# A change to a kernel

A Trainium2 kernel in raw Bass. Each change is traced through the code before it is run; then its result is given, and at the end why.

## The inputs

From the reference program:

~~~python
D_MODEL = 1024
BATCH = 1
SEQ = 512
DEPTH = 2
N_A_LAYERS = DEPTH // 2
N_B_LAYERS = DEPTH - N_A_LAYERS
HEAD_DIM = 64
EPS = 1e-6
ROPE_THETA = 10000.0
MLSTM_HEADS = 4
MLSTM_DV = (3 * D_MODEL // 4) // MLSTM_HEADS
MLSTM_DQK = MLSTM_DV // 2
MLSTM_QK_W = MLSTM_HEADS * MLSTM_DQK
MLSTM_V_W = MLSTM_HEADS * MLSTM_DV
MLSTM_CHUNK = 64
GATE_SOFTCAP = 15.0
M_INIT = -1e30
SWA_Q_HEADS = (3 * D_MODEL // 4) // HEAD_DIM
SWA_KV_HEADS = 4
SWA_Q_W = SWA_Q_HEADS * HEAD_DIM
SWA_KV_W = SWA_KV_HEADS * HEAD_DIM
SWA_WINDOW = 128
MEM_TOKENS = 256
MEM_HEADS = 4
MEM_HEAD_DIM = (D_MODEL // 4) // MEM_HEADS
MEM_W = MEM_HEADS * MEM_HEAD_DIM
A_IN_W = 2 * MLSTM_QK_W + 2 * MLSTM_V_W + 2 * MLSTM_HEADS + MEM_W
B_IN_W = SWA_Q_W + MEM_W
MIX_W = MLSTM_V_W + MEM_W
D_FF = ((8 * D_MODEL // 3 + 255) // 256) * 256
CHUNK = 64
Q_BLOCK = 128
N_MIXERS = 2
HEAD_DIM_2 = 128
N_MEM = 256
MEM_WIDTH = MEM_HEADS * HEAD_DIM_2
MIX_WIDTH = 2 * D_MODEL
CONV_WIDTH = MIX_WIDTH - MEM_WIDTH
def setup_inputs(seed=0):
    out = dict(first_inputs(seed))
    for name, value in second_inputs(seed + 1).items():
        if name != "x":
            out[name + "_2"] = value
    return out
def setup_inputs(seed=0):
    import zlib
    import numpy as np
    out = dict(_drawn_inputs(seed))
    spreads = {}
    factors = {'sinks_b': 6.921,
     'mem_ln_g_2': 7.032,
     'mem_ln_b_2': 8.0,
     'a_conv_b_2': 8.0,
     'a_ln_g_2': 6.067,
     'a_ln_b_2': 8.0,
     'a_post_b_2': 3.908,
     'b_w_mkv_2': 4.938,
     'b_post_b_2': 5.681}
    for name, (base, spread) in spreads.items():
        noise = np.random.default_rng([zlib.crc32(name.encode()), seed]).standard_normal(out[name].shape)
        drawn = base * np.exp(spread * noise) if base else spread * noise
        out[name] = __import__('jax').numpy.asarray(drawn.astype(out[name].dtype))
    for name, factor in factors.items():
        out[name] = (out[name] * factor).astype(out[name].dtype)
    return out
~~~

## The kernel

This version passes the check below. Parts that the changes do not touch are left out, as marked.

~~~python
import math
from contextlib import contextmanager
import numpy as np
import concourse.bass as bass
from concourse import mybir
F32 = mybir.dt.float32
F32R = mybir.dt.float32r
I32 = mybir.dt.int32
ALU = mybir.AluOpType
ACT = mybir.ActivationFunctionType
AX = mybir.AxisListType
ENG = mybir.EngineType
P = 128
D = 1024
KB = D // P
SEQ = 512
NT = SEQ // P
MEMT = 2
MEM = MEMT * P
EPS = 1e-6
LN_EPS = 1e-5
NEG = -1e30
UNIT = 2048
LH, LQK, LV = 4, 96, 192
# ... lines 25 to 30 left out
SH, SKV, HD = 12, 4, 64
DFF = 2816
FB = DFF // P
CONVW, TAPS = 1536, 31
CB = CONVW // P
AH = 12
IH, IHD = 8, 64
# ... lines 38 to 51 stand in the diff
K_ID, K_ONE = 0, 128
K_BLOCK = 256
K_TRI, K_SWA, K_CAUS, K_INV = K_BLOCK, K_BLOCK + 128, K_BLOCK + 384, K_BLOCK + 896
# ... lines 55 to 79 left out
class Signal:
# ... lines 81 to 84 left out
    def value(self, more=0):
        n = self.n + more
        return n if self.trip is None else self.trip + n
    def now(self, more=0):
        return self.sem, self.value(more)
    def mark(self, ins, by=1):
        ins.then_inc(self.sem, by)
        return self.expect(by)
# ... lines 93 to 96 left out
def loop(nc, trips, engines, per_trip):
    before = {s: s.n for s in Signal.every}
    with nc.Fori(0, trips, engines=engines) as i:
        for s, by in per_trip.items():
            s.trip = i * by
        yield i
    real = {s: s.n - before[s] for s in Signal.every if s.n != before[s]}
    assert real == {s: b for s, b in per_trip.items() if b}, {s.sem.name: b for s, b in real.items()}
    for s, by in per_trip.items():
        s.trip, s.n = None, before[s] + trips * by
def weave(*lists):
    at = [((i + 0.5) / len(steps), n, i) for n, steps in enumerate(lists) for i in range(len(steps))]
    for _, n, i in sorted(at):
        lists[n][i]()
def wait(engine, *tokens):
    for sem, value in tokens:
        if isinstance(value, int) and value <= 0:
            continue
        engine.wait_ge(sem, value)
# ... lines 116 to 122 left out
def build(nc, x_in, mem_in, mem2_in, pos_in, cols_in, rows_in, const_in, weights_in, out):
    pe, act, dve, pool, sp = nc.tensor, nc.scalar, nc.vector, nc.gpsimd, nc.sync
    Signal.every = []
    sig = lambda name: Signal(nc, name)
# ... lines 127 to 132 stand in the diff
    hi, lo = sig("split_hi"), sig("split_lo")
    used = sig("unit_used")
    full = sig("group_full")
    free = [sig(f"bank{b}_read") for b in range(8)]
    A, V, G = sig("act_done"), sig("dve_done"), sig("pool_done")
    n_units = weights_in.shape[0]
    at = [16512]
    def place(name, shape, dtype=F32, offset=None):
        size = 4 * int(np.prod(shape[1:]))
        if offset is None:
            offset, at[0] = at[0], at[0] + (size + 31) // 32 * 32
        return nc.alloc_sbuf_tensor_at(name, shape, dtype, offset=offset)
    const = place("const", [P, N_CONST])
    cols = place("cols", [P, N_COLS])
    row_a = place("row_a", [P, D])
    row_b = place("row_b", [P, D])
# ... lines 149 to 154 stand in the diff
    XH = place("XH", [P, KB, SEQ], F32R)
    XL = place("XL", [P, KB, SEQ], F32R)
    RAW = [place(f"RAW{j}", [P, UNIT]) for j in range(2)]
    WH = [place(f"WH{j}", [P, UNIT], F32R) for j in range(2)]
    WL = [place(f"WL{j}", [P, UNIT], F32R) for j in range(2)]
    big = at[0]
    BIG = (229344 - big) // 32 * 32
    assert BIG >= 2 * FB * SEQ * 4, BIG
    S_buf = [place(f"S{j}", [P, SEQ], offset=x_base + 2048 * j) for j in range(4)]
# ... lines 164 to 166 left out
    scr = place("scr", [P, 2048], offset=x_base + 24576)
    mix_x = place("mix_x", [P, NT, D], offset=x_base)
    HH = place("HH", [P, FB, SEQ], F32R, offset=big)
    HL = place("HL", [P, FB, SEQ], F32R, offset=big + FB * SEQ * 4)
    xn = place("xn", [P, NT, D], offset=big + 73728)
    mix_b = place("mix_b", [P, NT, D], offset=big)
# ... lines 173 to 181 left out
    kv_tok = place("kv_tok", [P, NT, 2 * SKV * HD], offset=big + 16384)
    kT = place("kT", [P, 2, SEQ], offset=big + 24576)
    kT_swapped = place("kT_swapped", [P, 2, SEQ], offset=big + 28672)
    qT = place("qT", [P, KB, SEQ], offset=big + 45184)
# ... lines 186 to 193 stand in the diff
               place("conv_in_1", [P, CH, SEQ + PAD], offset=misc)]
    kv2 = [place("kv2_0", [P, 2048], offset=misc + 13056), place("kv2_1", [P, 2048], offset=misc + 12288)]
    S_mem = [place(f"Sm{j}", [P, MEM], offset=misc + 21248 + 1024 * j) for j in range(4)]
    T_mem = [place(f"Tm{j}", [P, MEM], offset=misc + 25344 + 1024 * j) for j in range(3)]
# ... lines 198 to 217 left out
    bank = [nc.alloc_psum_tensor(f"bank{b}", [P, SEQ], F32) for b in range(8)]
    ring = [0, 0]
    def product_bank():
        b = ring[0] % 4
        ring[0] += 1
        wait(pe, free[b].now())
        return b
    spare = [4, 4]
    def spare_bank():
        b = spare[0] + ring[1] % spare[1]
        ring[1] += 1
        wait(pe, free[b].now())
        return b
    ident = const[:, K_ID:K_ID + P]
# ... lines 232 to 238 stand in the diff
    t_pos = loaded.mark(sp.dma_start(pos[:, :], pos_in), 16)
    mem_tok = [place(f"mem_tok{m}", [P, MEMT, D], offset=big + 57344 + 8192 * m) for m in range(2)]
    for m, src in enumerate((mem_in, mem2_in)):
        loaded.mark(sp.dma_start(mem_tok[m][:, :, :], src[0].rearrange("(t p) d -> p t d", p=P)), 16)
# ... lines 243 to 246 left out
        rows_in[R_GATE:N_ROWS].rearrange("(a n) -> a n", a=1).partition_broadcast(P)), 16)
    def quiet():
        return [s.now() for s in (A, V, G, full, used, lo, *free)]
    def load_row(dst, start, n=D):
        wait(pool, *quiet())
        src = rows_in[start:start + n].rearrange("(a n) -> a n", a=1).partition_broadcast(P)
        return rows.mark(pool.dma_start(dst[:, 0:n], src), 16)
    for j in range(2):
        sp.dma_start(RAW[j][:, :], weights_in[j]).then_inc(raw[j].sem, 16)
    with nc.Fori(1, n_units // 2, engines=[ENG.SP]) as i:
        for j in range(2):
            sp.wait_ge(lo.sem, i * 2 + (j - 1))
            sp.dma_start(RAW[j][:, :], weights_in[i * 2 + j]).then_inc(raw[j].sem, 16)
    rest_by = [dve]
    def low_parts_on(engine):
        rest_by[0] = engine
        wait(engine, lo.now())
    def split_next():
# ... lines 265 to 267 left out
        wait(act, raw[j].expect(16), used.now())
# ... lines 269 to 272 left out
        pe.matmul(ps, ah, bh, start=first, stop=False)
        pe.matmul(ps, ah, bl, start=False, stop=False)
        return pe.matmul(ps, al, bh, start=False, stop=last)
    def unit_steps(n, epilogue, widths=(P, P), first=0):
        state, results, steps = {}, [], []
# ... lines 278 to 280 left out
        def block(c, w, at, kb):
# ... lines 282 to 285 left out
            mm = three_passes(bank[b][0:w, 0:n], WH[j][:, s], WL[j][:, s], XH[:, kb, first:first + n],
# ... lines 287 to 294 left out
        for c, w in enumerate(widths):
            steps += [lambda c=c, w=w, at=at, kb=kb: block(c, w, at, kb) for kb in range(KB)]
            at += w
        steps.append(end)
        return steps
# ... lines 300 to 308 stand in the diff
            wait(pe, (lo.sem, used.value(1)))
            if ready is not None:
                wait(pe, ready[ks[-1]])
            for t in range(tiles):
                if k0 == 0:
                    banks.append(product_bank())
                for kb in ks:
                    th, tl, k = tokens(kb)
                    tt = slice(first + t * P, first + (t + 1) * P)
                    s = slice((kb - k0) * n, (kb - k0 + 1) * n)
                    mm = three_passes(bank[banks[t]][:, 0:n], th[:, k, tt], tl[:, k, tt],
                                      WH[j][:, s], WL[j][:, s], kb == 0, kb == k_blocks - 1)
                if t == tiles - 1:
                    token = used.mark(mm)
                elif end:
                    token = full.mark(mm)
                if end:
                    results.append((banks[t], token))
# ... lines 327 to 332 stand in the diff
    def settle():
        dve.tensor_copy(small[:, 204:205], ident[:, 0:1])
    def inverse_root(v, eps):
        t = V.mark(dve.tensor_scalar(v, v, eps, None, ALU.add))
# ... lines 337 to 339 left out
    def rms_scale(src, tiles, ready, junk=None):
        wait(act, *ready)
        wait(dve, *ready)
        junk = junk or (scr[:, 0:D], scr[:, D:2 * D])
        for t in range(tiles):
            if t % 2:
                A.mark(act.activation(junk[0], src[:, t, :], ACT.Square, scale=1.0 / 32,
                                      accum_out=small[:, t:t + 1]))
            else:
                V.mark(dve.tensor_tensor_reduce(junk[1], src[:, t, :], src[:, t, :], 1.0 / D, 0.0,
                                                ALU.mult, ALU.add, small[:, t:t + 1]))
            wait(act, A.now())
            wait(dve, V.now())
        wait(dve, A.now())
        inverse_root(small[:, 0:tiles], EPS)
    def turn_split(src, tiles, ready, g=None, b=None, first=0):
        n = tiles * P
        wait(pe, *ready)
        for kb in range(KB):
            k = spare_bank()
            for t in range(tiles):
                mm = pe.transpose(bank[k][:, t * P:(t + 1) * P], src[:, t, kb * P:(kb + 1) * P], ident)
            token = full.mark(mm)
            ps = bank[k][:, 0:n]
            high, low = XH[:, kb, first:first + n], XL[:, kb, first:first + n]
            wait(act, token)
            wait(dve, token)
            if b is not None:
                plain = scr2[kb % 2][:, 0:n]
                wait(act, V.now())
                u = A.mark(act.activation(plain, ps, ACT.Identity, scale=col(g, kb), bias=col(b, kb)))
                wait(act, u)
                h = free[k].mark(act.activation(high, plain, ACT.Copy))
                wait(dve, h)
                V.mark(dve.tensor_tensor(low, plain, high.bitcast(F32), ALU.subtract))
            else:
                scale = 1.0 if g is None else col(g, kb)
                h = A.mark(act.activation(high, ps, ACT.Copy, scale=scale))
                wait(dve, h)
                free[k].mark(dve.scalar_tensor_tensor(out=low, in0=ps, scalar=scale, in1=high.bitcast(F32),
# ... lines 380 to 404 stand in the diff
        return {s: per[s.sem.name] for s in Signal.every if s.sem.name in per}
    def weights_per_trip(units, more):
        per = {hi: units, lo: units, used: units, raw[0]: 8 * units, raw[1]: 8 * units}
# ... lines 408 to 422 stand in the diff
            yield [(stage, step - d) for stage, d in reversed(list(zip(stages, delays))) if 0 <= step - d < count]
    def pipeline(jobs, stages, delays=(0, 2, 3, 4)):
        spare[:] = [0, 8]
        for step in staggered(len(jobs), stages, delays):
# ... lines 427 to 430 left out
    def turn_probabilities(i, width, ready):
        wait(pe, ready)
        k = spare_bank()
        for c in range(width // P):
            mm = pe.transpose(bank[k][:, c * P:(c + 1) * P], scratch[0][i % len(scratch[0])][:, c * P:(c + 1) * P], ident)
        token = full.mark(mm)
        wait(act, token)
        return free[k].mark(act.activation(scratch[1][i % len(scratch[1])][:, 0:width], bank[k][:, 0:width], ACT.Copy))
    def softmax(i, k, width, scale, token, mask=None, sink=None):
        S = scratch[0][i % len(scratch[0])][:, 0:width]
        ps = bank[k][:, 0:width]
# ... lines 442 to 459 left out
    def reciprocal_of_sum(i, ready, sink=False, width=0):
        wait(dve, ready)
        if sink:
            wait(dve, V.mark(dve.tensor_tensor(stat(2, i), stat(2, i), stat(3, i), ALU.add)))
        v = V.mark(dve.reciprocal(stat(4, i), stat(2, i)))
        if width:
            wait(dve, v)
            S = scratch[0][i % len(scratch[0])][:, 0:width]
            v = V.mark(dve.tensor_scalar(S, S, stat(4, i), None, ALU.mult))
        return v
    def memory_first(layer, qb, ready):
        wait(pe, *ready)
# ... lines 472 to 484 left out
        def values(i, job):
# ... lines 486 to 492 left out
            wait(dve, full.mark(mm), recip)
# ... lines 494 to 496 left out
    def memory_keys():
# ... lines 498 to 502 left out
        turn_split(m1, MEMT, [token], g=GC_MEM[0])
        turn_split(m1, MEMT, [], g=GC_MEM[1], first=MEM)
        def keys(dst):
            def epilogue(results):
                for c, (b, token) in enumerate(results):
                    wait(act, token)
                    free[b].mark(act.activation(dst(c), bank[b][:, 0:MEM], ACT.Copy))
            return epilogue
        for layer in range(2):
# ... lines 512 to 518 left out
        turn_split(m2, MEMT, [token], g=GC_LNG, b=GC_LNB)
        for layer in range(2):
# ... lines 521 to 524 left out
            wait(act, *bank_tokens())
            parked.mark(act.dma_start(mem_park[layer], kv[:, :]), 16)
    def fetch_memory(layer):
        wait(pool, parked.now(), *quiet())
        return pooled.mark(pool.dma_start(kv2[layer][:, :], mem_park[layer]), 16)
    def layer_norm_stats(src, t):
        for c in range(2):
            v = V.mark(dve.bn_stats(small[:, 108 + 12 * t + 6 * c:114 + 12 * t + 6 * c], src[:, 512 * c:512 * c + 512]))
        wait(dve, v)
        v = V.mark(dve.bn_aggr(small[:, 100 + 2 * t:102 + 2 * t], small[:, 108 + 12 * t:120 + 12 * t]))
        wait(dve, v)
        inverse_root(small[:, 101 + 2 * t:102 + 2 * t], LN_EPS)
    def mlstm():
        wait(dve, *bank_tokens())
# ... lines 539 to 557 left out
        wait(dve, full.mark(mm))
# ... lines 559 to 564 left out
        for h in range(LH):
            if h:
                wait(dve, full.now())
# ... lines 568 to 574 left out
        for h in range(2 * LH):
# ... lines 576 to 578 left out
            wait(act, full.mark(mm))
            free[k].mark(act.activation(qkT[0:LQK, h, :], bank[k][0:LQK, :], ACT.Copy,
                                        scale=1.0 if h < LH else LQK ** -0.5))
        for c in range(2):
# ... lines 583 to 586 left out
            wait(act, full.mark(mm))
            free[k].mark(act.activation(mqT[:, c, :], bank[k][:, :], ACT.Copy))
        wait(dve, *bank_tokens())
        wait(pe, *bank_tokens())
        jobs = [(t, h) for t in range(NT) for h in range(LH)]
        got = {}
        def scores(i, job):
# ... lines 594 to 599 left out
            wait(dve, full.now())
# ... lines 601 to 624 left out
        def values(i, job):
# ... lines 626 to 629 left out
            for s in range(t + 1):
                mm = pe.matmul(bank[k][:, 0:LV], scratch[1][i % len(scratch[1])][:, s * P:(s + 1) * P],
                               proj[:, s, COL_V + h * LV:COL_V + (h + 1) * LV], start=s == 0, stop=s == t)
            wait(act, full.mark(mm), recip)
            m = free[k].mark(act.activation(mixed[:, t, h * LV:(h + 1) * LV], bank[k][:, 0:LV], ACT.Copy,
                                            scale=stat(4, i)))
        pipeline(jobs, [scores, divide, turn, values])
        wait(act, *bank_tokens())
        for i, (t, h) in enumerate(jobs):
            a = A.mark(act.activation(scr[:, 512:512 + LV], mixed[:, t, h * LV:(h + 1) * LV], ACT.Square,
                                      scale=LV ** -0.5, accum_out=small[:, 64 + i:65 + i]))
            wait(act, a)
        wait(dve, a, rows.now())
        inverse_root(small[:, 64:80], EPS)
        for t in range(NT):
            a = A.mark(act.activation(proj[:, t, COL_O:COL_O + 768], proj[:, t, COL_O:COL_O + 768], ACT.Sigmoid))
            for h in range(LH):
                s = slice(h * LV, (h + 1) * LV)
                v = V.mark(dve.scalar_tensor_tensor(out=mixed[:, t, s], in0=mixed[:, t, s],
                                                    scalar=small[:, 64 + 4 * t + h:65 + 4 * t + h],
# ... lines 650 to 685 left out
    def rotate(buf, heads, ready):
        wait(dve, *ready)
# ... lines 688 to 704 left out
    def sliding():
        rotate(q_tok, SH, bank_tokens())
        wait(pe, V.now(), *bank_tokens())
        for src, blocks, dst in ((q_tok, KB, qT), (kv_tok, 2, kT)):
            for c in range(blocks):
# ... lines 710 to 712 left out
                wait(act, full.mark(mm))
                free[k].mark(act.activation(dst[:, c, :], bank[k][:, :], ACT.Copy))
        wait(pe, *bank_tokens())
        wait(dve, *bank_tokens())
# ... lines 717 to 722 left out
        def scores(i, job):
# ... lines 724 to 729 left out
            mm = pe.matmul(bank[k][:, 0:w], qT[r, h // 2, t * P:(t + 1) * P],
# ... lines 731 to 737 left out
        def values(i, job):
# ... lines 739 to 743 left out
            for c in range(n):
                mm = pe.matmul(bank[k][:, 0:HD], scratch[1][i % len(scratch[1])][:, c * P:(c + 1) * P],
                               kv_tok[:, t - n + 1 + c, 256 + (h // 3) * HD:256 + (h // 3 + 1) * HD],
                               start=c == 0, stop=c == n - 1)
            wait(dve, full.mark(mm), recip)
            free[k].mark(dve.tensor_scalar(mixed[:, t, h * HD:(h + 1) * HD], bank[k][:, 0:HD],
# ... lines 750 to 757 stand in the diff
            for j in range(2):
                def hidden(results):
                    (bg, tg), (bu, tu) = results
                    wait(act, tg, V.now())
                    a = free[bg].mark(act.activation(silu[j], bank[bg][:, :], ACT.Silu))
                    wait(dve, a, tu, A.now())
                    v = free[bu].mark(dve.tensor_tensor(silu[j], silu[j], bank[bu][:, :], ALU.mult))
                    wait(act, v)
                    a = A.mark(act.activation(HH[:, i * 2 + j, :], silu[j], ACT.Copy))
                    wait(dve, a)
# ... lines 768 to 787 stand in the diff
    row = load_row(row_a, R_MIXPOST[0])
    mlstm()
# ... lines 790 to 806 stand in the diff
            for j in range(2):
                unit_features(SEQ, epilogue_of(i * 2 + j))
    def to_feature(dst, first, func=ACT.Copy):
        def of(unit):
            def epilogue(results):
                for c, (b, token) in enumerate(results):
                    wait(act, token)
# ... lines 814 to 847 stand in the diff
            wait(pool, read[i - 4] if i >= 4 else full.now())
            got[i] = G.mark(pool.tensor_copy(q_ring[i % 4][:, :], job["query"]))
        def scores(i, job):
# ... lines 851 to 855 left out
            if job["bias"] is not None:
                S = S_ring[i % len(S_ring)][:, 0:w]
                wait(dve, token)
                wait(dve, job["bias"](S))
# ... lines 860 to 868 left out
        def values(i, job):
# ... lines 870 to 872 left out
            for c in range(n):
                mm = pe.matmul(bank[k][:, 0:P], job["value"](c), T_ring[i % len(T_ring)][:, c * P:(c + 1) * P],
                               start=c == 0, stop=c == n - 1)
            wait(act, full.mark(mm))
            free[k].mark(act.activation(job["out"], bank[k][:, 0:P], ACT.Copy))
        for step in staggered(len(jobs), [stage_query, scores, divide, turn, values], (0, 2, 4, 5, 6)):
# ... lines 879 to 888 left out
    def gate_units(i):
        return unit_steps(SEQ, to_feature(gate, 0, ACT.Silu)(i * 2)) + \
            unit_steps(SEQ, to_feature(gate, 0, ACT.Silu)(i * 2 + 1))
# ... lines 892 to 898 stand in the diff
    unit_features(SEQ, to_feature(Y, AH + 2)(0))
    wait(dve, *quiet())
    for half in conv_in:
        v = V.mark(dve.memset(half[:, :, 0:PAD], 0.0))
    def convolve(out, src, c, n):
        def pair(k):
            for tap in range(k, min(k + 2, TAPS)):
# ... lines 906 to 911 left out
                else:
                    wait(dve, V.now(-1))
                    V.mark(dve.scalar_tensor_tensor(out=acc, in0=src(tap), scalar=w, in1=acc,
                                                    op0=ALU.mult, op1=ALU.add))
        def both():
            wait(dve, V.now())
            V.mark(dve.tensor_tensor(out, out, odd_taps[:, 0:n], ALU.add))
            wait(dve, V.now())
        return [lambda k=k: pair(k) for k in range(0, TAPS, 2)] + [both]
    low_parts_on(pool)
    for half in range(2):
        with loop(nc, CH // 2, everyone, signals(PER_CONV)) as i:
            made = {}
            def glu(j):
                def epilogue(results):
                    (ba, ta), (bg, tg) = results
                    wait(act, tg)
                    a = free[bg].mark(act.activation(silu[j], bank[bg][:, :], ACT.Sigmoid))
                    wait(dve, a, ta)
                    made[j] = free[ba].mark(dve.tensor_tensor(conv_in[half][:, i * 2 + j, PAD:PAD + SEQ], silu[j],
                                                              bank[ba][:, :], ALU.mult))
# ... lines 933 to 940 left out
    wait(pe, *quiet())
    wait(act, V.now())
    wait(pool, *quiet())
    with loop(nc, NT, everyone, signals(PER_GATE3)) as i:
        whole = convolve(Y[:, i + CH, :], lambda k: conv_in[1][:, i, k:k + SEQ], i + CH, SEQ)
        quarters = []
        for j in range(2):
            quarters += convolve(Y[:, CB - 2 + j, bass.ds(i * P, P)],
                                 lambda k, j=j: conv_in[1][:, CH - 2 + j, bass.ds(i * P + k, P)], CB - 2 + j, P)
# ... lines 950 to 965 stand in the diff
        v = V.mark(dve.tensor_tensor(Y[:, c, :], Y[:, c, :], mean, ALU.subtract))
# ... lines 967 to 989 stand in the diff
        def epilogue(results):
            for (dst, w), (b, token) in zip(targets, results):
                wait(act, token)
                free[b].mark(act.activation(dst, bank[b][0:w, :], ACT.Copy))
# ... lines 994 to 998 left out
    wait(pe, *bank_tokens())
    wait(dve, *bank_tokens())
    k = spare_bank()
    for t in range(NT):
        mm = pe.transpose(bank[k][:, t * P:(t + 1) * P], dvT[:, t * P:(t + 1) * P], ident)
    wait(act, full.mark(mm))
    free[k].mark(act.activation(d_val[:, :, :], bank[k][:, :].rearrange("p (t d) -> p t d", t=NT), ACT.Copy))
    k = spare_bank()
    for t in range(NT):
        mm = pe.transpose(bank[k][:, t * IH:(t + 1) * IH], wiT[0:IH, t * P:(t + 1) * P], const[0:IH, K_ID:K_ID + IH])
    wait(dve, full.mark(mm))
# ... lines 1010 to 1012 left out
    for e in (pe, dve, act, pool):
        wait(e, *bank_tokens(), V.now())
# ... lines 1015 to 1053 left out
    for e in (pe, act, dve, pool):
        wait(e, *quiet())
    with loop(nc, AH // 3, everyone, signals(PER_GATE4)) as i:
        jobs = []
        memory = memory_jobs(i, 1)
        for g in range(3):
            h = i * 3 + g
            for t in range(NT):
                w = (t + 1) * P
                def bias(S, h=h, t=t, w=w):
# ... lines 1064 to 1067 left out
                jobs.append({"query": Y[:, h, t * P:(t + 1) * P], "keys": dkT[:, 0:w], "width": w, "bias": bias,
                             "value": lambda c: d_val[:, c, :], "out": Y[:, h, t * P:(t + 1) * P]})
            jobs.append(memory[g])
# ... lines 1071 to 1080 stand in the diff
        flat = block.reshape(P, -1)
        unit = np.zeros((P, UNIT), np.float32)
        unit[:, :flat.shape[1]] = flat
        units.append(unit)
    def rows_of(w):
        return w.reshape(-1, P, w.shape[1]).transpose(1, 0, 2)
    def token_chunks(w, n, per_unit=4):
        r = rows_of(w)
        for c in range(0, w.shape[1], n):
            for k in range(0, r.shape[1], per_unit):
                add(r[:, k:k + per_unit, c:c + n])
    def feature_blocks(w, pairs):
        r = rows_of(w)
        for p in pairs:
            both = np.zeros((P, KB, 256), np.float32)
            at = 0
            for c, n in p:
# ... lines 1098 to 1103 stand in the diff
        feature_blocks(a["w_mem_kv"][layer], run(0, 2))
        token_chunks(a["w_mem_kv"][layer][:, 256:], 256, per_unit=8)
    for w in (a["a_w_mkv_2"][0], a["b_w_mkv_2"][0]):
        feature_blocks(w, run(0, 4))
        token_chunks(w[:, 512:], 512)
    def first(layer):
# ... lines 1110 to 1117 left out
    token_chunks(a["w_kv"], 512)
    first(1)
    w = a["a_w_in_2"][0]
# ... lines 1121 to 1127 stand in the diff
    at_ki = at_qi + IH * IHD
    at_mq = at_ki + IHD + IH
    feature_blocks(w, [((at_ki, IHD), (at_ki + IHD, IH))])
    feature_blocks(w, run(at_qi, 4))
    feature_blocks(w, run(at_kv, 2))
# ... lines 1133 to 1139 stand in the diff
    from concourse.bass_utils import run_bass_kernel_spmd
    a = {k: np.asarray(v) for k, v in inputs.items()}
    def by_feature(v):
# ... lines 1143 to 1154 stand in the diff
        "positions": np.ascontiguousarray(a["positions"].reshape(NT, P).T),
        "cols": np.ascontiguousarray(cols), "rows": rows, "constants": constants(),
        "weights": pack_weights(a),
    }
    nc = bacc.Bacc("TRN2", target_bir_lowering=False, num_devices=1)
    args = [nc.dram_tensor(n, v.shape, mybir.dt.from_np(v.dtype), kind="ExternalInput").ap()
# ... lines 1161 to 1165 left out
~~~

## The check

Each version is built for the chip and then run in the instruction-level simulator with its race detector on. The run must end, and the outputs must be finite and agree with the reference within bounds. A version can fail by a data race, a semaphore race, a deadlock, NaN or inf, wrong values, a read of memory that it has not written, or a refusal by the build. The simulator fills memory that was never written with NaN and refuses most reads of bytes that still belong to an earlier tile.

## Change 1, to the kernel above

~~~diff
--- before.py
+++ after.py
@@ -38,14 +38,15 @@
 TOPK = SEQ // 4
 MIXB = 2048 // P
 ALPHA = 4.0 ** 0.25
-GC_MIX, GC_FFN, GC_KV, GC_MEM, GC_LNG, GC_LNB = (0, 8), (16, 24), 32, (40, 48), 56, 64
-GC_TAP = 72
+GC_MEM, GC_LNG, GC_LNB = (0, 8), 16, 24
+GC_TAP = 32
 GC_CB = GC_TAP + CB * TAPS
 GC_CG, GC_CBETA = GC_CB + CB, GC_CB + 2 * CB
 N_COLS = GC_CB + 3 * CB
 R_MIXPOST, R_FFNPOST = (0, 2048), (1024, 3072)
 R_APG, R_APB, R_BPG, R_BPB = 4096, 5120, 6144, 7168
-R_MLSTM = 8192
+R_MIXPRE, R_FFNPRE, R_KV = (8192, 9216), (10240, 11264), 12288
+R_MLSTM = 13312
 R_GATE = R_MLSTM + LH * LV
 R_SINK = R_GATE + 2 * LH
 N_ROWS = R_SINK + SH
@@ -127,6 +128,7 @@
     loaded = sig("loaded")
     parked = sig("parked")
     mem_park = nc.dram_tensor("mem_park", (2, P, 2048), F32, kind="Internal").ap()
+    stored = sig("stored")
     pooled = sig("pool_loads")
     rows = sig("rows")
     raw = [sig("raw_even"), sig("raw_odd")]
@@ -149,6 +151,9 @@
     small = place("small", [P, 256])
     rotary = place("rotary", [P, 2, NT, 32])
     minus_half = small[:, 240:256]
+    rms_eps, ln_eps = small[:, 224:228], small[:, 228:232]
+    mix_squares, mix_root = small[:, 80:88], small[:, 88:92]
+    x_root = small[:, 0:4]
     small_rows = place("small_rows", [P, 32])
     x_res = place("x_res", [P, NT, D])
     x_base = at[0]
@@ -186,8 +191,11 @@
     Y = place("Y", [P, MIXB, SEQ], offset=big)
     gate = place("gate", [P, MIXB, SEQ], offset=big + 32768)
     YH = place("YH", [P, KB, SEQ], F32R, offset=big + 32768)
-    YL = place("YL", [P, KB, SEQ], F32R, offset=big + 49152)
     misc = big + 65536
+    YL = place("YL", [P, KB, SEQ], F32R, offset=misc)
+    squared = [place(f"squared{j}", [P, SEQ], offset=misc + 16384 + 2048 * j) for j in range(4)]
+    mean = place("mean", [P, SEQ], offset=misc + 24576)[:, :]
+    dev = place("dev", [P, SEQ], offset=misc + 26624)[:, :]
     PAD = TAPS - 1
     CH = CB // 2
     conv_in = [place("conv_in_0", [P, CH, SEQ + PAD], offset=big + 32768),
@@ -232,7 +240,9 @@
     ones = const[:, K_ONE:K_ONE + P]
     def col(base, k):
         return cols[:, base + k:base + k + 1]
-    wait(pool, G.mark(pool.memset(minus_half, -0.5)))
+    G.mark(pool.memset(minus_half, -0.5))
+    G.mark(pool.memset(rms_eps, EPS))
+    wait(pool, G.mark(pool.memset(ln_eps, LN_EPS)))
     loaded.mark(sp.dma_start(const[:, 0:K_END_1], const_in[:, 0:K_END_1]), 16)
     loaded.mark(sp.dma_start(cols[:, :], cols_in), 16)
     pos = place("pos", [P, NT], I32, offset=x_base)
@@ -300,9 +310,9 @@
     def unit_features(n, epilogue, widths=(P, P), first=0):
         for step in unit_steps(n, epilogue, widths, first):
             step()
-    def chunk_tokens(n, k_blocks, tiles, tokens, epilogue, per_unit=4, first=0, ready=None):
+    def chunk_steps(n, k_blocks, tiles, tokens, epilogue, per_unit=4, first=0, ready=None):
         banks, results = [], []
-        for k0 in range(0, k_blocks, per_unit):
+        def unit(k0):
             ks = range(k0, min(k0 + per_unit, k_blocks))
             end = ks[-1] == k_blocks - 1
             j = used.n % 2
@@ -327,6 +337,10 @@
             if end:
                 epilogue(results)
             split_next()
+        return [lambda k0=k0: unit(k0) for k0 in range(0, k_blocks, per_unit)]
+    def chunk_tokens(*args, **more):
+        for step in chunk_steps(*args, **more):
+            step()
     from_x = lambda kb: (XH, XL, kb)
     from_y = lambda kb: (XH, XL, kb) if kb < KB else (YH, YL, kb - KB)
     from_h = lambda kb: (HH, HL, kb)
@@ -380,25 +394,81 @@
                                                       op0=ALU.mult, op1=ALU.subtract))
         wait(pe, V.now(), *[f.now() for f in free[4:]])
     scr2 = [place(f"scr2_{j}", [P, MEM], offset=big + 53248 + 1024 * j) for j in range(2)]
-    def rms_turn(src, g, ready):
-        rms_scale(src, NT, ready)
-        for t in range(NT):
-            token = V.mark(dve.tensor_scalar(xn[:, t, :], src[:, t, :], small[:, t:t + 1], None, ALU.mult))
-        turn_split(xn, NT, [token], g=g)
-    def post_norm_add(mix, ready, row):
-        rms_scale(mix, NT, ready)
-        wait(dve, row)
-        for t in range(NT):
-            token = V.mark(dve.scalar_tensor_tensor(out=mix[:, t, :], in0=mix[:, t, :], scalar=small[:, t:t + 1],
-                                                    in1=row_a[:, :], op0=ALU.mult, op1=ALU.mult))
-            wait(dve, token)
-            token = V.mark(dve.tensor_tensor(x_res[:, t, :], x_res[:, t, :], mix[:, t, :], ALU.add))
-        return token
-    def copy_out(dst):
+    def root_on_pool(v, eps, ready):
+        wait(pool, *ready)
+        wait(pool, G.mark(pool.tensor_tensor(v, v, eps[:, 0:v.shape[-1]], ALU.add)))
+        return G.mark(pool.tensor_tensor(v, v, minus_half[:, 0:v.shape[-1]], ALU.pow))
+    def turn_tile(src, t, ready):
+        wait(pe, ready)
+        banks = []
+        for half in range(2):
+            k = spare_bank()
+            for q in range(4):
+                kb = 4 * half + q
+                mm = pe.transpose(bank[k][:, q * P:(q + 1) * P], src[:, t, kb * P:(kb + 1) * P], ident)
+            banks.append((k, full.mark(mm)))
+        return banks
+    def parts_of_tile(t, banks):
+        for half, (k, token) in enumerate(banks):
+            ps = bank[k][:, :].rearrange("p (q n) -> p q n", q=4)
+            high = XH[:, 4 * half:4 * half + 4, t * P:(t + 1) * P]
+            low = XL[:, 4 * half:4 * half + 4, t * P:(t + 1) * P]
+            wait(act, token)
+            h = A.mark(act.activation(high, ps, ACT.Copy))
+            wait(dve, h)
+            free[k].mark(dve.tensor_tensor(low, ps, high.bitcast(F32), ALU.subtract))
+    def norm_and_turn(mix=None, row=None, pre=None, squares=True):
+        for e in (act, dve, pool):
+            wait(e, *quiet())
+        added, turned = {}, {}
+        if mix is not None:
+            two = mix_squares.rearrange("p (t c) -> p t c", c=2)
+            total = G.mark(pool.tensor_tensor(mix_root, two[:, :, 0], two[:, :, 1], ALU.add))
+            wait(dve, root_on_pool(mix_root, rms_eps, [total]), row)
+            for t in range(NT):
+                added[t] = V.mark(dve.scalar_tensor_tensor(out=mix_b[:, t, :], in0=mix[:, t, :],
+                                                           scalar=mix_root[:, t:t + 1], in1=row_a[:, :],
+                                                           op0=ALU.mult, op1=ALU.mult))
+            wait(act, added[NT - 1])
+        def add(t):
+            if mix is None:
+                return
+            engine, done = (dve, V) if t == 0 else (pool, G)
+            wait(engine, added[t])
+            added[t] = done.mark(engine.tensor_tensor(x_res[:, t, :], x_res[:, t, :], mix_b[:, t, :], ALU.add))
+        def scale_and_turn(t):
+            before = [added[t]] if mix is not None else []
+            if pre is None:
+                turned[t] = turn_tile(x_res, t, before[0])
+                return
+            root = x_root[:, t:t + 1]
+            if squares:
+                wait(act, *before)
+                a = A.mark(act.activation(xn[:, t, :], x_res[:, t, :], ACT.Square, scale=1.0 / 32, accum_out=root))
+                wait(dve, root_on_pool(root, rms_eps, [a]))
+            wait(dve, pre)
+            v = V.mark(dve.scalar_tensor_tensor(out=xn[:, t, :], in0=x_res[:, t, :], scalar=root,
+                                                in1=row_b[:, :], op0=ALU.mult, op1=ALU.mult))
+            turned[t] = turn_tile(xn, t, v)
+        for step in range(NT + 2):
+            if step < NT:
+                add(step)
+            if 0 <= step - 1 < NT:
+                scale_and_turn(step - 1)
+            if 0 <= step - 2:
+                parts_of_tile(step - 2, turned[step - 2])
+        wait(pe, *[f.now() for f in free[4:]])
+    def copy_out(dst, sums=None):
         def epilogue(results):
             for t, (b, token) in enumerate(results):
                 wait(act, token)
-                free[b].mark(act.activation(dst(t), bank[b][:, 0:dst(t).shape[-1]], ACT.Copy))
+                ps = bank[b][:, 0:dst(t).shape[-1]]
+                copied = act.activation(dst(t), ps, ACT.Copy)
+                if sums is None:
+                    free[b].mark(copied)
+                else:
+                    wait(act, A.mark(copied))
+                    free[b].mark(act.activation(ps, ps, ACT.Square, scale=1.0 / 32, accum_out=sums(t)))
         return epilogue
     compute = [ENG.PE, ENG.Activation, ENG.DVE]
     def signals(per):
@@ -408,15 +478,12 @@
         for s, by in more.items():
             per[s] = per.get(s, 0) + by
         return per
-    def chunks(count, n, k_blocks, tokens, dst, per_unit=4, rolled=True, ready=None):
-        units = -(-k_blocks // per_unit)
-        if rolled:
-            with loop(nc, count, compute, weights_per_trip(
-                    units, {full: NT - 1, free[0]: 1, free[1]: 1, free[2]: 1, free[3]: 1})) as i:
-                chunk_tokens(n, k_blocks, NT, tokens, copy_out(lambda t: dst(t, i * n)), per_unit, ready=ready)
-        else:
-            for i in range(count):
-                chunk_tokens(n, k_blocks, NT, tokens, copy_out(lambda t: dst(t, i * n)), per_unit, ready=ready)
+    def chunks(count, n, k_blocks, tokens, dst, sums=None):
+        per = {full: NT - 1, free[0]: 1, free[1]: 1, free[2]: 1, free[3]: 1, A: NT if sums else 0}
+        with loop(nc, count, compute, weights_per_trip(-(-k_blocks // 4), per)) as i:
+            chunk_tokens(n, k_blocks, NT, tokens,
+                         copy_out(lambda t: dst(t, i * n), sums and (lambda t: sums(t, i))))
+    squares_of_mix = lambda t, chunk: mix_squares[:, bass.ds(chunk + 2 * t, 1)]
     bank_tokens = lambda: [f.now() for f in free]
     def staggered(count, stages, delays):
         for step in range(count + delays[-1]):
@@ -750,8 +817,7 @@
                                            stat(4, i), None, ALU.mult))
         pipeline(jobs, [scores, divide, turn, values])
     silu = [row_b[:, 0:512], row_b[:, 512:1024]]
-    def feed_forward(layer):
-        rms_turn(x_res, GC_FFN[layer], [V.now()])
+    def feed_forward(layer, next_row):
         row = load_row(row_a, R_FFNPOST[layer])
         per = weights_per_trip(2, {A: 2, V: 2, full: 2, free[0]: 1, free[1]: 1, free[2]: 1, free[3]: 1})
         with loop(nc, FB // 2, compute, per) as i:
@@ -768,20 +834,22 @@
                     V.mark(dve.tensor_tensor(HL[:, i * 2 + j, :], silu[j],
                                              HH[:, i * 2 + j, :].bitcast(F32), ALU.subtract))
                 unit_features(SEQ, hidden)
+        pre = next_row and load_row(row_b, next_row)
         wait(pe, V.now(), A.now())
-        chunks(2, 512, FB, from_h, lambda t, c: mix_x[:, t, bass.ds(c, 512)])
-        return post_norm_add(mix_x, bank_tokens(), row)
+        chunks(2, 512, FB, from_h, lambda t, c: mix_x[:, t, bass.ds(c, 512)], squares_of_mix)
+        norm_and_turn(mix_x, row, pre)
     def out_first(layer, row):
         turn_split(mixed, NT, [V.now(), A.now(), *bank_tokens()])
-        chunks(2, 512, KB, from_x, lambda t, c: mix_b[:, t, bass.ds(c, 512)])
-        return post_norm_add(mix_b, bank_tokens(), row)
+        pre = load_row(row_b, R_FFNPRE[layer])
+        chunks(2, 512, KB, from_x, lambda t, c: mix_b[:, t, bass.ds(c, 512)], squares_of_mix)
+        norm_and_turn(mix_b, row, pre)
     split_next()
     split_next()
     for e in (pe, act, dve):
         wait(e, t_loaded, t_rows)
     rotary_tables()
     memory_keys()
-    rms_turn(x_res, GC_MIX[0], [V.now(), A.now()])
+    norm_and_turn(pre=load_row(row_b, R_MIXPRE[0]))
     wait(act, parked.now())
     chunks(6, A_CHUNK, KB, from_x, lambda t, c: proj[:, t, bass.ds(c, A_CHUNK)])
     load_row(row_b, R_MLSTM, LH * LV)
@@ -790,17 +858,17 @@
     wait(act, V.now())
     memory_first(0, lambda c: mqT[:, c, :], bank_tokens())
     out_first(0, row)
-    feed_forward(0)
-    rms_turn(x_res, GC_KV, [V.now()])
+    feed_forward(0, R_KV)
+    pre = load_row(row_b, R_MIXPRE[1])
     chunk_tokens(512, KB, NT, from_x, copy_out(lambda t: kv_tok[:, t, :]))
     rotate(kv_tok, SKV, bank_tokens())
-    rms_turn(x_res, GC_MIX[1], [V.now()])
+    norm_and_turn(pre=pre, squares=False)
     chunks(2, 512, KB, from_x, lambda t, c: q_tok[:, t, bass.ds(c, 512)])
     row = load_row(row_a, R_MIXPOST[1])
     sliding()
     memory_first(1, lambda c: qT[:, 6 + c, :], bank_tokens())
     out_first(1, row)
-    feed_forward(1)
+    feed_forward(1, None)
     def feature_units(units, epilogue_of, more, pairs=True):
         per = weights_per_trip(2, {full: 2, free[0]: 1, free[1]: 1, free[2]: 1, free[3]: 1, **more})
         with loop(nc, units // 2, compute, per) as i:
@@ -814,34 +882,55 @@
                     free[b].mark(act.activation(dst[:, unit * 2 + (first + c), :], bank[b][:, :], func))
             return epilogue
         return of
-    def second_out(last, g_row, b_row):
-        wait(dve, *quiet())
-        ready = {}
-        for c in range(MIXB):
-            v = V.mark(dve.tensor_tensor(Y[:, c, :], Y[:, c, :], gate[:, c, :], ALU.mult))
-            ready[c] = v
-        for c in range(MIXB):
-            h, l, k = (XH, XL, c) if c < KB else (YH, YL, c - KB)
-            wait(act, ready[c] if c < KB else ready[MIXB - 1])
-            a = A.mark(act.activation(h[:, k, :], Y[:, c, :], ACT.Copy))
-            wait(dve, a)
-            ready[c] = V.mark(dve.tensor_tensor(l[:, k, :], Y[:, c, :], h[:, k, :].bitcast(F32), ALU.subtract))
-        load_row(row_a, g_row)
-        row = load_row(row_b, b_row)
-        chunks(2, 512, MIXB, from_y, lambda t, c: mix_b[:, t, bass.ds(c, 512)] if not isinstance(c, int)
-               else mix_b[:, t, c:c + 512], rolled=not last, ready=ready)
-        wait(dve, *bank_tokens(), row)
+    order = [*range(AH, MIXB), *range(AH)]
+    ready = {}
+    def gated(p):
+        c = order[p]
+        v = V.mark(dve.tensor_tensor(Y[:, c, :], Y[:, c, :], gate[:, c, :], ALU.mult))
+        wait(act, v)
+        h, _, k = from_y(p)
+        ready[p] = A.mark(act.activation(h[:, k, :], Y[:, c, :], ACT.Copy))
+    def low_part(p):
+        h, l, k = from_y(p)
+        wait(dve, ready[p])
+        ready[p] = V.mark(dve.tensor_tensor(l[:, k, :], Y[:, order[p], :], h[:, k, :].bitcast(F32), ALU.subtract))
+    def out_chunk(c):
+        def epilogue(results):
+            for t, (b, token) in enumerate(results):
+                x = x_res[:, t, c * 512:(c + 1) * 512]
+                wait(dve, token)
+                v = free[b].mark(dve.scalar_tensor_tensor(out=x, in0=x, scalar=ALPHA, in1=bank[b][:, :],
+                                                          op0=ALU.mult, op1=ALU.add))
+                wait(dve, v)
+                V.mark(dve.bn_stats(small[:, 108 + 12 * t + 6 * c:114 + 12 * t + 6 * c], x))
+        return chunk_steps(512, MIXB, NT, from_y, epilogue, ready=ready)
+    def second_norm(row, store):
+        wait(dve, V.now())
         for t in range(NT):
-            v = V.mark(dve.scalar_tensor_tensor(out=x_res[:, t, :], in0=x_res[:, t, :], scalar=ALPHA,
-                                                in1=mix_b[:, t, :], op0=ALU.mult, op1=ALU.add))
+            v = V.mark(dve.bn_aggr(small[:, 100 + 2 * t:102 + 2 * t], small[:, 108 + 12 * t:120 + 12 * t]))
+        spread = small[:, 100:108].rearrange("p (t s) -> p t s", s=2)[:, :, 1]
+        wait(dve, root_on_pool(spread, ln_eps, [v]), row)
+        turned = {}
+        def finish(t):
+            x = x_res[:, t, :]
+            v = V.mark(dve.tensor_scalar(x, x, small[:, 100 + 2 * t:101 + 2 * t], small[:, 101 + 2 * t:102 + 2 * t],
+                                         ALU.subtract, ALU.mult))
             wait(dve, v)
-            layer_norm_stats(x_res[:, t, :], t)
-            v = V.mark(dve.tensor_scalar(x_res[:, t, :], x_res[:, t, :], small[:, 100 + 2 * t:101 + 2 * t],
-                                         small[:, 101 + 2 * t:102 + 2 * t], ALU.subtract, ALU.mult))
-            wait(dve, v)
-            v = V.mark(dve.tensor_tensor(x_res[:, t, :], x_res[:, t, :], row_a[:, :], ALU.mult))
-            wait(dve, v)
-            v = V.mark(dve.tensor_tensor(x_res[:, t, :], x_res[:, t, :], row_b[:, :], ALU.add))
+            v = V.mark(dve.tensor_tensor(x, x, row_a[:, :], ALU.mult))
+            engine, done = (pool, G) if t % 2 else (dve, V)
+            wait(engine, v)
+            return done.mark(engine.tensor_tensor(x, x, row_b[:, :], ALU.add))
+        if store:
+            for t in range(NT):
+                wait(act, finish(t))
+                stored.mark(act.dma_start(out[0, t * P:(t + 1) * P, :], x_res[:, t, :]), 16)
+            return
+        for step in range(NT + 1):
+            if step < NT:
+                turned[step] = turn_tile(x_res, step, finish(step))
+            if step:
+                parts_of_tile(step - 1, turned[step - 1])
+        wait(pe, *[f.now() for f in free[4:]])
     def staged_jobs(jobs, q_ring, S_ring, T_ring):
         got, read, steps = {}, {}, []
         def stage_query(i, job):
@@ -892,7 +981,6 @@
     everyone = [ENG.PE, ENG.Activation, ENG.DVE, ENG.Pool]
     t_kv = fetch_memory(0)
     t_const = pooled.mark(pool.dma_start(const[:, K_BLOCK:N_CONST], const_in[:, K_END_1:]), 16)
-    turn_split(x_res, NT, quiet())
     for e in (pe, act, dve):
         wait(e, t_const)
     unit_features(SEQ, to_feature(Y, AH)(0))
@@ -950,16 +1038,22 @@
         weave(gate_units(i), staged_jobs(memory_jobs(i, 0), q_now, S_mem, T_mem), whole + quarters)
     low_parts_on(dve)
     scratch[:] = [S_buf, T_buf]
-    mean, dev = scr[:, 0:SEQ], scr[:, SEQ:2 * SEQ]
-    wait(pe, V.now())
-    wait(dve, *quiet())
-    wait(act, *quiet())
+    for e in (pe, dve, act):
+        wait(e, *quiet())
+    load_row(row_a, R_APG)
+    row = load_row(row_b, R_APB)
+    for p in range(4):
+        gated(p)
+    for p in range(4):
+        low_part(p)
     k = spare_bank()
     for c in range(CB):
         mm = pe.matmul(bank[k][:, :], ones, Y[:, c, :], start=c == 0, stop=c == CB - 1)
     wait(dve, full.mark(mm))
     v = free[k].mark(dve.tensor_scalar(mean, bank[k][:, :], 1.0 / CONVW, None, ALU.mult))
     wait(dve, v)
+    chunk = out_chunk(0)
+    chunk[0]()
     k = spare_bank()
     squares = {}
     for c in range(CB):
@@ -967,23 +1061,31 @@
         wait(act, v)
         if c >= 4:
             wait(act, squares[c - 4])
-        a = A.mark(act.activation(S_buf[c % 4][:, :], Y[:, c, :], ACT.Square))
+        a = A.mark(act.activation(squared[c % 4][:, :], Y[:, c, :], ACT.Square))
         wait(pe, a)
-        squares[c] = full.mark(pe.matmul(bank[k][:, :], ones, S_buf[c % 4][:, :], start=c == 0, stop=c == CB - 1))
+        squares[c] = full.mark(pe.matmul(bank[k][:, :], ones, squared[c % 4][:, :], start=c == 0, stop=c == CB - 1))
     wait(dve, squares[CB - 1])
     v = free[k].mark(dve.tensor_scalar(dev, bank[k][:, :], 1.0 / CONVW, LN_EPS, ALU.mult, ALU.add))
     wait(act, v)
     a = A.mark(act.activation(dev, dev, ACT.Sqrt))
     wait(dve, a)
     v = V.mark(dve.reciprocal(dev, dev))
-    wait(dve, v, A.now())
-    for c in range(CB):
-        v = V.mark(dve.tensor_tensor(Y[:, c, :], Y[:, c, :], dev, ALU.mult))
-        wait(act, v)
-        A.mark(act.activation(Y[:, c, :], Y[:, c, :], ACT.Silu, scale=col(GC_CG, c), bias=col(GC_CBETA, c)))
-    second_out(False, R_APG, R_APB)
+    wait(dve, v)
+    smooth = {}
+    def normalized(p):
+        c = order[p]
+        wait(act, V.mark(dve.tensor_tensor(Y[:, c, :], Y[:, c, :], dev, ALU.mult)))
+        smooth[p] = A.mark(act.activation(Y[:, c, :], Y[:, c, :], ACT.Silu, scale=col(GC_CG, c), bias=col(GC_CBETA, c)))
+    def gated_after(p):
+        wait(dve, smooth[p])
+        gated(p)
+    for step in staggered(CB, [normalized, gated_after, low_part], (0, 2, 3)):
+        for stage, i in step:
+            stage(MIXB - CB + i)
+    for step in chunk[1:] + out_chunk(1):
+        step()
+    second_norm(row, False)
     t_kv = fetch_memory(1)
-    turn_split(x_res, NT, quiet())
     for e in (pe, act, dve):
         wait(e, t_kv)
     def into(targets):
@@ -1071,10 +1173,17 @@
         jobs.append(memory[3])
         weave(gate_units(i), staged_jobs(jobs, q_dsa, S_dsa, T_dsa))
     scratch[:] = [S_buf, T_buf]
-    second_out(True, R_BPG, R_BPB)
-    wait(act, V.now())
-    stored = sig("stored")
-    wait(act, stored.mark(act.dma_start(out[0].rearrange("(t p) d -> p t d", p=P), x_res[:, :, :]), 16))
+    load_row(row_a, R_BPG)
+    row = load_row(row_b, R_BPB)
+    for e in (dve, act):
+        wait(e, *quiet())
+    for step in staggered(MIXB, [gated, low_part], (0, 1)):
+        for stage, p in step:
+            stage(p)
+    for step in out_chunk(0) + out_chunk(1):
+        step()
+    second_norm(row, True)
+    wait(act, stored.now())
 def pack_weights(a):
     units = []
     def add(block):
@@ -1098,6 +1207,8 @@
                 both[:, :, at:at + n] = r[:, :, c:c + n]
                 at += n
             add(both)
+    def memory_first(w):
+        return np.concatenate([w[AH * P:], w[:AH * P]])
     def run(start, blocks):
         return [((start + 2 * P * i, P), (start + 2 * P * i + P, P)) for i in range(blocks // 2)]
     for layer in range(2):
@@ -1121,7 +1232,7 @@
     feature_blocks(w, run(2 * CONVW, 4))
     feature_blocks(w, [((j * P, P), (CONVW + j * P, P)) for j in range(CB)])
     feature_blocks(w, run(2 * CONVW + 512, MIXB))
-    token_chunks(a["a_w_out_2"][0], 512)
+    token_chunks(memory_first(a["a_w_out_2"][0]), 512)
     w = a["b_w_in_2"][0]
     at_kv = AH * P
     at_qi = at_kv + 2 * P
@@ -1133,7 +1244,7 @@
     feature_blocks(w, run(at_mq, 4))
     feature_blocks(w, run(0, AH))
     feature_blocks(w, run(at_mq + 512, MIXB))
-    token_chunks(a["b_w_out_2"][0], 512)
+    token_chunks(memory_first(a["b_w_out_2"][0]), 512)
     return np.stack(units)
 def kernel(**inputs):
     from concourse import bacc
@@ -1143,12 +1254,12 @@
         return v.reshape(-1, P).T
     taps = a["a_conv_w_2"][0].reshape(TAPS, CB, P).transpose(2, 1, 0).reshape(P, CB * TAPS)
     cols = np.concatenate(
-        [by_feature(v) for v in (a["g_mix_pre"][0], a["g_mix_pre"][1], a["g_ffn_pre"][0], a["g_ffn_pre"][1],
-                                 a["g_kv"], a["g_mem"][0], a["g_mem"][1], a["mem_ln_g_2"], a["mem_ln_b_2"])]
+        [by_feature(v) for v in (a["g_mem"][0], a["g_mem"][1], a["mem_ln_g_2"], a["mem_ln_b_2"])]
         + [taps] + [by_feature(v) for v in (a["a_conv_b_2"][0], a["a_ln_g_2"][0], a["a_ln_b_2"][0])], axis=1)
     rows = np.concatenate(
         [a["g_mix_post"][0], a["g_ffn_post"][0], a["g_mix_post"][1], a["g_ffn_post"][1],
          a["a_post_g_2"][0], a["a_post_b_2"][0], a["b_post_g_2"][0], a["b_post_b_2"][0],
+         a["g_mix_pre"][0], a["g_mix_pre"][1], a["g_ffn_pre"][0], a["g_ffn_pre"][1], a["g_kv"],
          a["g_mlstm_out"][0], a["b_gates_a"][0], a["sinks_b"][0]])
     arrays = {
         "x": a["x"], "mem": a["mem"], "mem_2": a["mem_2"],
~~~

### Trace

1. The hunks in order.
 - Constants: five gain vectors move from `cols` (480 to 440 columns) to `rows`.
 - Setup: `stored` is created early, and `small` gets `rms_eps` 224:228, `ln_eps` 228:232, `mix_squares` 80:88, `mix_root` 88:92 and `x_root` 0:4.
 - Layout: `YL` moves to `misc`; `squared`, `mean` and `dev` are placed in `misc`.
 - `chunk_tokens` becomes `chunk_steps`.
 - `rms_turn` and `post_norm_add` give way to `norm_and_turn`, `turn_tile`, `parts_of_tile` and `root_on_pool`.
 - `copy_out` and `chunks` gain `sums`.
 - `feed_forward` and `out_first` prefetch `pre` into `row_b`.
 - `second_out` becomes `gated`, `low_part`, `out_chunk` and `second_norm`.
 - Packing: `memory_first` on two output weights, five new rows.

2. Gain rows. `cols` now starts with g_mem 0 and 1 (0, 8), LN gain 16, LN bias 24, taps 32, which is the packed order. Rows: eight vectors of 1024 end at 8192, then five more end at 13312 = `R_MLSTM`. The packing agrees.

3. Space. `dev` ends at misc + 28672 = big + 94208. The earlier `T_mem` ended at misc + 25344 + 3072 = big + 93952, 256 bytes lower, while `cols` gives back 160. The full total needs unprinted lines; the visible placements suggest a few KiB of margin.

4. `YH` over `gate`. Does a high part overwrite a gate block still needed? `order` is 12..15, 0..11. Position p ≥ 8 writes `YH[p-8]`, the bytes of `gate[p-8]`, which was read at position p-4. At p=8, gate[0] was read at p=4; at p=15, gate[7] was read at p=11. `wait(act, v)` waits for the later DVE multiply, so the read is over. `YL` no longer covers gate blocks 8..15. Closed.

5. `misc` overlaps. `YL` covers conv_in_1 and part of kv2; `squared`, `mean` and `dev` cover the rest of kv2, `S_mem` and `T_mem`. Before writing, PE, DVE and ACT wait `*quiet()`, and in the second layer DVE and ACT do. `fetch_memory(1)` also waits `quiet()`, which includes `used` and `full`. Closed.

6. Weight order. `from_y(p)` pairs position p with `Y[order[p]]`; `memory_first` puts rows 12*128 onward first. The two permutations match.

7. First output chunk. `chunk[0]()` runs with positions 0..3 ready: `ready[3]` is a V token after all four low parts. It leaves product banks 0..3 open while the variance matmuls use `spare_bank`, banks 4..7 provided `spare` is back at [4, 4]; that reset is not printed. The trailing `free[4:]` waits presume it. Later units look up `ready[7]`, `[11]`, `[15]` at call time, after the staggered loop filled them. In it, `normalized(p)` overwrites Y only after DVE waited `squares[CB - 1]`, which PE raised after every ACT square, so the removed `A.now()` is covered.

8. `norm_and_turn`, feed-forward case. `mix_x` lies where XH lies. DVE scales all four tiles into `mix_b`; `wait(act, added[NT - 1])` precedes any `parts_of_tile` write. `mix_b` lies over HH and `xn` over HL, both finished by `quiet()`. Tile 0 is added on DVE, tiles 1..3 on Pool, each after its V token, and transposes or squares wait `added[t]`. Pool touches SBUF only.

9. Transposes by tile. Two banks per tile: tile 0 uses two spares, tile 1 the other two, tile 2 comes back to the first. Parts of tile 0 are issued at step 2 and tile 2 turns at step 3, so `free[k]` already names the DVE read. ACT's read precedes DVE's through `h`. After the last tile PE waits all four spare counts. No cycle appears.

10. Squares in `chunks`. Per trip: four `A.mark(copied)`, three `full`, one `free` per product bank. `per` names A as NT = 4, so the loop assertion holds. Squaring writes fp32 back into its own PSUM bank after waiting the copy; the Trainium skill's PSUM page allows 4-byte ScalarE writes. Columns are chunk + 2t, and `two[:, :, 0] + two[:, :, 1]` adds the right pairs.

11. `squares=False`. `x_root` is kept from the R_KV norm; only `chunk_tokens` and `rotate` lie between, and x_res is unchanged. The row_b reload waits `quiet()`. Nothing printed writes columns 0..3 there.

12. `silu` shares `row_b`. The FFN prefetch waits `quiet()`, so the last HL subtraction has read silu. In `hidden`, ACT waits `V.now()`, covering the norm's last read of row_b. Closed.

13. The `rows` semaphore. `row` (row_a) is issued, then `pre` (row_b), and DVE waits `row`, 16 below `pre`. Can `pre` meet that wait? `quiet()` does not contain `rows`, so in `feed_forward(0, R_KV)` and `out_first(1, row)` both loads may be in flight. In `out_first(0)` mLSTM already waited `rows.now()`. The Trainium skill's DMA page warns that with two DMAs in flight on one semaphore a lower threshold may pass early. In practice row_a's load is issued a whole FFN loop or attention phase earlier and on the same Pool queue. Whether the detector accepts that order is not settled by the printed lines.

14. `second_norm`. `bn_stats` follows each in-place update through `v`; `wait(dve, V.now())` precedes `bn_aggr`. Pool raises the strided variances with `ln_eps` and `minus_half`, both four wide. `row` is the final total of both loads. Odd tiles add on Pool after V; transpose or ACT store waits the returned token, and `stored.now()` counts four stores.

15. Weighing. Data order, layout and counts close. The riskiest new access is DVE's read of row_a behind an intermediate `rows` value; only its long lead and shared queue speak for it. A pass is the likelier forecast, with a semaphore race as the main alternative.

Verdict before the run: it passes the check (chance of passing: 64 in 100).

### Result

The version failed with a semaphore race.

~~~text
SemaphoreRace: DVE (I-3943) waits for semaphore $104 rows >= 80, which can be met by Pool (I-3192) (incremented it to 80) and also by Pool (I-3436) (incremented it to 96): on hardware the wait may pass after either.
~~~

## Trying a fix

Step 13 found it: the message's wait for `rows` >= 80 is DVE's `row` wait for `R_FFNPOST[0]`; Pool's 96 is the `R_KV` prefetch. The counts imply that the left-out `small_rows` load likely marks another signal. Ordering every load in `load_row` also mends `out_first(1, row)`.

~~~diff
--- before.py
+++ after.py
@@ -259,5 +259,5 @@
         return [s.now() for s in (A, V, G, full, used, lo, *free)]
     def load_row(dst, start, n=D):
-        wait(pool, *quiet())
+        wait(pool, rows.now(), *quiet())
         src = rows_in[start:start + n].rearrange("(a n) -> a n", a=1).partition_broadcast(P)
         return rows.mark(pool.dma_start(dst[:, 0:n], src), 16)
~~~

Pool now issues each row load only after all earlier increments of `rows` have arrived, so the increment to 96 is ordered after those counted by the wait for 80, and likewise later. Pool waits only on loads it has already issued, outside any printed loop, so no deadlock or count change follows. The remaining risk is a second fault behind this one, in the new norms, the `misc` overlaps or the left-out space and `spare` lines. Chance of passing: 79 in 100.

The patched version passed the check.

The pass confirms that ordering each row load behind the earlier ones removes the reported race; the patched version was not run on a chip. `out_first(1, row)` was not tested alone, and the remark on the `small_rows` load is a guess at a left-out line. The wait gives up the overlap of paired loads, also for `R_APG` with `R_APB` and `R_BPG` with `R_BPB`, where DVE waits for the final total and needed no such order.

## Why change 1 failed

A wait for a count is safe from an increment ordered after the wait or after the increments it counted. The Trainium skill's DMA page gives the chip side: two DMAs in flight on one semaphore can fill a count early, so DVE could read a partly stale `row_a`; the long FFN lead makes that likely rare. Before the change each printed wait on `rows` took the latest total.

The trace in hindsight. Step 13 reached the very wait and both loads, then let it go: "In practice row_a's load is issued a whole FFN loop or attention phase earlier and on the same Pool queue." It assumed that a long lead and a shared queue could stand for an order. The same DMA page that it cites says that neither the same engine nor the same queue orders two DMAs, and that completion is known only at the full count. Seeing that `return [s.now() for s in (A, V, G, full, used, lo, *free)]` omits `rows`, and that no wait on `rows` stands between the two loads, would have settled it before the run.

Its exemption of `out_first(0, row)` is right: mLSTM's `wait(dve, a, rows.now())` had already waited for `row`, and the next load follows that wait through `quiet()`. Its other site, `out_first(1, row)`, shows the same pattern in the printed lines, though left-out lines of `sliding` could hold a wait on `rows`, and the wait in `load_row` of the patched version orders that pair too. Step 15 ranked timing above the missing order.

To carry over. When a change prefetches a second DMA on a semaphore before the first DMA's count has been waited for, add up the totals. If a later wait still takes the first total, the second increment must be ordered after that wait or after the increments that it counted; a wait for the latest total needs no such order. Issue lead and a shared queue are no such order.
